# A change to a kernel

A Trainium2 kernel in raw Bass. Each change is traced through the code before it is run; then its result is given, and at the end why.

## The inputs

From the reference program:

~~~python
D_MODEL = 1024
BATCH = 1
SEQ = 256
DEPTH = 1
HEAD_DIM = 128
DN_HEADS = 4
DN_WIDTH = DN_HEADS * HEAD_DIM
DN_CONV = 4
DN_CHUNK = 64
MB_HEADS = 4
MB_WIDTH = MB_HEADS * HEAD_DIM
MB_BLOCK = 256
MB_TOPK = 3
MB_QCHUNK = 32
ROPE_THETA = 500000.0
ROPE_DIM = HEAD_DIM // 4
N_EXPERTS = 32
TOP_K = 4
D_FF = D_MODEL
SWIGLU_LIMIT = 7.0
SWIGLU_ALPHA = 1.702
MOE_ROWS = 256
NORM_EPS = 1e-6
IN_SPLITS = (DN_WIDTH, DN_WIDTH, DN_WIDTH, DN_WIDTH, DN_HEADS, DN_HEADS,
             MB_WIDTH, MB_WIDTH, MB_WIDTH, D_MODEL, D_MODEL)
IN_WIDTH = 4 * DN_WIDTH + 2 * DN_HEADS + 3 * MB_WIDTH + 2 * D_MODEL
kernel_name = 'hybrid_deltanet_moba_moe_block'
_drawn_inputs = setup_inputs
def setup_inputs(seed: int = 0) -> dict:
    key = jax.random.key(seed)
    ks = jax.random.split(key, 24)
    f32 = jnp.float32
    L, D = DEPTH, D_MODEL
    def nrm(k, shape, fan_in):
        return jax.random.normal(k, shape, f32) * (fan_in ** -0.5)
    def gain(k, shape):
        return 1.0 + 0.05 * jax.random.normal(k, shape, f32)
    dt = jnp.exp(jax.random.uniform(ks[12], (L, DN_HEADS), f32, np.log(1e-3), np.log(1e-1)))
    return {
        'x': jax.random.normal(ks[0], (BATCH, SEQ, D), f32),
        'c': jax.random.normal(ks[1], (BATCH, D), f32),
        'w_ada': nrm(ks[2], (L, D, 6 * D), D),
        'b_ada': 0.02 * jax.random.normal(ks[3], (L, 6 * D), f32),
        'g_pre_mix': gain(ks[4], (L, D)),
        'g_post_mix': gain(ks[5], (L, D)),
        'g_pre_ffn': gain(ks[6], (L, D)),
        'g_post_ffn': gain(ks[7], (L, D)),
        'w_in': nrm(ks[8], (L, D, IN_WIDTH), D),
        'conv_w': nrm(ks[9], (L, DN_CONV, 3 * DN_WIDTH), DN_CONV),
        'a_log': jnp.log(jax.random.uniform(ks[10], (L, DN_HEADS), f32, 1.0, 16.0)),
        'dt_bias': dt + jnp.log(-jnp.expm1(-dt)),
        'g_dn_out': gain(ks[11], (L, HEAD_DIM)),
        'w_br_a': nrm(ks[13], (L, DN_WIDTH, D), DN_WIDTH),
        'w_br_b': nrm(ks[14], (L, MB_WIDTH, D), MB_WIDTH),
        'w_o': nrm(ks[15], (L, D, D), D),
        'w_router': nrm(ks[16], (L, D, N_EXPERTS), D),
        'b_router': 0.01 * jax.random.normal(ks[17], (L, N_EXPERTS), f32),
        'w_gu': nrm(ks[18], (L, N_EXPERTS, D, 2 * D_FF), D),
        'b_gu': 0.01 * jax.random.normal(ks[19], (L, N_EXPERTS, 2 * D_FF), f32),
        'w_down': nrm(ks[20], (L, N_EXPERTS, D_FF, D), D_FF),
        'b_down': 0.01 * jax.random.normal(ks[21], (L, N_EXPERTS, D), f32),
    }
def setup_inputs(seed=0):
    import zlib
    import numpy as np
    out = dict(_drawn_inputs(seed))
    spreads = {}
    factors = {'b_gu': 8.0, 'b_down': 8.0}
    for name, (base, spread) in spreads.items():
        noise = np.random.default_rng([zlib.crc32(name.encode()), seed]).standard_normal(out[name].shape)
        drawn = base * np.exp(spread * noise) if base else spread * noise
        out[name] = __import__('jax').numpy.asarray(drawn.astype(out[name].dtype))
    for name, factor in factors.items():
        out[name] = (out[name] * factor).astype(out[name].dtype)
    return out
~~~

## The kernel

This version passes the check below. Parts that the changes do not touch are left out, as marked.

~~~python
import numpy as np
import concourse.bass as bass
from concourse import mybir
from contextlib import ExitStack
F32 = mybir.dt.float32
BF16 = mybir.dt.bfloat16
I32 = mybir.dt.int32
ALU = mybir.AluOpType
ACT = mybir.ActivationFunctionType
AX = mybir.AxisListType
P = 128
D = 1024
S = 256
NT = S // P
KD = D // P
# ... lines 16 to 21 left out
NE = 32
TOPK = 4
F = 1024
KF = F // P
SLOTS = 64
MAXJ = NE + S * TOPK // SLOTS
JC = MAXJ + 1
EPS = 1e-6
LIMIT = 7.0
ALPHA = 1.702
NEG = -1e30
BLK = 256
UNIT = KD * BLK
GU_UNITS = KD
DN_UNITS = KF // 2
UPE = GU_UNITS + DN_UNITS
RING = 16
ROW_BANK = (6, 7, 0, 1)
GROUP = 4
LAPS = GROUP * UPE // RING
OWN = 12
MIX_RING = 6
CONST = {}
_at = 0
# ... lines 46 to 52 stand in the diff
def shape_constants():
    c = np.zeros((P, NCONST), np.float32)
    def put(name, value):
        a, n = CONST[name]
        c[:value.shape[0], a:a + n] = value
    i, j = np.arange(P)[:, None], np.arange(P)[None, :]
# ... lines 59 to 76 left out
    put("slot", np.broadcast_to(np.arange(SLOTS, dtype=np.float32), (P, SLOTS)))
    inv = np.float32(500000.0) ** (-np.arange(HALF_ROPE, dtype=np.float32) / np.float32(HALF_ROPE))
    ang = (np.arange(S, dtype=np.float32)[:, None] * inv[None, :]).astype(np.float32).astype(np.float64)
    cos, sin = np.cos(ang).T.astype(np.float32), np.sin(ang).T.astype(np.float32)
    put("cos", np.concatenate([cos, cos]))
    put("sin", np.concatenate([-sin, sin]))
# ... lines 83 to 88 stand in the diff
    with ctx:
        def sb(name, shape, dt=F32):
            return ctx.enter_context(nc.sbuf_tensor(name, shape, dt))
        def sem(name):
            return ctx.enter_context(nc.semaphore(name))
        B = [ctx.enter_context(nc.psum_tensor(f"bank{i}", [P, 512], F32)) for i in range(8)]
        ring = sb("ring", [P, OWN * UNIT])
        cst = sb("cst", [P, NCONST])
        hT = sb("hT", [P, KD * S])
        qkv = sb("qkv", [P, 3 * H * S])
        zT = sb("zT", [P, H * S])
        mbx = sb("mbx", [P, 3 * H * S])
        gates = sb("gates", [P, 2 * KD * S])
        oT = sb("oT", [P, 2 * H * S])
        rows = sb("rows", [P, 2 * D])
        xs = sb("xs", [P, NT * D])
        mod = sb("mod", [P, 5 * D])
        col = sb("col", [P, 8 + 16 + 48 + 1 + 8 + 8])
# ... lines 107 to 113 stand in the diff
        ident, ones = const("ident"), const("ones")
        gcol, bcol = col[:, 0:8], col[:, 8:24]
        convw = col[:, 24:72]
        gdn = col[:, 72:73]
        ccol = col[:, 73:81]
        hTk = hT[:, :].rearrange("p (k t) -> p k t", k=KD)
        qT, kT, vT = (qkv[:, i * H * S:(i + 1) * H * S] for i in range(3))
        gv = [gates[:, i * KD * S:(i + 1) * KD * S] for i in range(2)]
# ... lines 122 to 138 left out
        def small(a, n):
            return sm[:, a:a + n]
# ... lines 141 to 146 left out
        ssum = small(120, 16)
        rsc = small(136, 16)
        mx = small(152, 16)
        baT = sm[0:8, 168:168 + S]
        rmsb = small(168, S)
# ... lines 152 to 157 stand in the diff
        gus = ffn[:, 0:1024]
        ysb = ffn[:, 1024:1536]
        cab = ffn[:, 1536:2048]
        xg = oT[:, 0:512]
# ... lines 162 to 171 stand in the diff
        GF, GM, SH2, G2 = (mod[:, i * D:(i + 1) * D] for i in range(4))
        gpm, gpf, gqf = (mbx[:, i * D:(i + 1) * D] for i in range(3))
        names = """const_in x_in small_in wba_in x2_in rows_in modb_in bdn_in silu_c zeros sq_x ss_x ssx_e rt_x col_ps h_ok
# ... lines 175 to 183 stand in the diff
        used = [sem(f"used{i}") for i in range(UPE)]
        plan = "c0 c1 c2 c3 k0 k1 q0 q1 v0 v1 z0 z1 mq0 mq1 mk0 mk1 r0 r1 mv0 M0 M1 r2 r3 mv1 M2 M3 r4 g0 r5 M4 M5 g1"
        plan += " r6 r7 g2 M6 M7 g3 s0 g4 t0 o0 s1 g5 t1 o1 s2 g6 t2 o2 s3 g7 t3 o3"
        plan = plan.split()
# ... lines 188 to 227 left out
        def _(sp):
            for i in range(NU):
                if i >= MIX_RING:
                    sp.wait_ge(s["unit_used"], i - MIX_RING + 1)
                v = slot(i % MIX_RING).rearrange("p (k n) -> p k n", k=4 if units[i][0][:2] == "br" else KD)
                sp.dma_start(v, unit_source(i)).then_inc(landed[i % MIX_RING], 16)
                if i == 0:
                    sp.dma_start(wba[:, :].rearrange("p (k n) -> p k n", k=KD),
                                 A["w_in"][:, 2048:2056].rearrange("(k p) n -> p k n", p=P)).then_inc(s["wba_in"], 16)
            def load(e, g):
# ... lines 238 to 244 left out
                sp.dma_start(dst, src).then_inc(landed[g % RING], 16)
            def group(e0, g0):
                last = None
                for g in range(g0, GROUP * UPE):
# ... lines 249 to 253 left out
                    sp.wait_ge(used[u], jobs)
                    load(e0 + g // UPE, g)
            for g in range(RING):
                if g < MIX_RING:
                    sp.wait_ge(s["unit_used"], NU - MIX_RING + g + 1)
# ... lines 259 to 269 stand in the diff
            with sp.Fori(1, NE // GROUP) as n:
                group(n * GROUP, 0)
            for t in range(NT):
                sp.wait_ge(s["fo"], t + 1)
                sp.dma_start(out[t * P:(t + 1) * P, :], xs[:, t * D:(t + 1) * D]).then_inc(s["out_d"], 16)
            sp.wait_ge(s["out_d"], 16 * NT)
        @block.gpsimd
        def _(pool):
            pool.memset(silc, 0.0).then_inc(s["zeros"], 1)
            pool.wait_ge(s["proj"], 4)
            pool.dma_start(cst[:, 2 * P:], A["cst"][:, 2 * P:]).then_inc(s["const2_in"], 16)
            for i, c in enumerate((2048, 3072, 4096, 5120)):
                pool.dma_start(mod[:, (i + 1) % 4 * D:((i + 1) % 4 + 1) * D], A["b_ada"][0:1, c:c + D].partition_broadcast(P)).then_inc(s["modb_in"], 16)
            for t in range(NT):
                pool.dma_start(xs[:, t * D:(t + 1) * D], A["x"][t * P:(t + 1) * P, :]).then_inc(s["x2_in"], 16)
            pool.dma_start(rbr, A["b_router"][0:1, :].partition_broadcast(P)).then_inc(s["x2_in"], 16)
            pool.dma_start(wrt[:, :].rearrange("p (k n) -> p k n", k=KD),
                           A["w_router"].rearrange("(k p) n -> p k n", p=P)).then_inc(s["x2_in"], 16)
            pool.wait_ge(s["ob_a"], H)
# ... lines 289 to 297 stand in the diff
            return sum(n[:-1] not in ("s", "t", "o") for n in plan[:USE[name] + 1])
        @block.scalar
        def _(act):
            def turn_done(kind, n):
                act.wait_ge(s["proj"], turns(f"{kind}{n}"))
            act.dma_start(hTk, A["xT"].rearrange("(k p) t -> p k t", p=P)).then_inc(s["x_in"], 16)
            act.dma_start(col[:, 0:81], A["columns"]).then_inc(s["small_in"], 16)
            act.dma_start(cst[:, 0:2 * P], A["cst"][:, 0:2 * P]).then_inc(s["const_in"], 16)
            act.dma_start(alog, A["a_log"][0:1, :].partition_broadcast(P)).then_inc(s["small_in"], 16)
            act.dma_start(dtb, A["dt_bias"][0:1, :].partition_broadcast(P)).then_inc(s["small_in"], 16)
# ... lines 308 to 311 left out
            act.activation(rows[:, :], hT[:, :], ACT.Square).then_inc(s["sq_x"], 1)
            act.wait_ge(s["ssx_e"], 1)
            act.activation(rmsb, rmsb, ACT.Sqrt).then_inc(s["rt_x"], 1)
            act.activation(alog, alog, ACT.Exp).then_inc(s["ach"], 1)
            act.wait_ge(s["ss_x"], 1)
            for q in range(4):
                turn_done("c", q)
                act.activation(rows[:, q * 512:(q + 1) * 512], bank("c", q), ACT.Copy).then_inc(s["a_read"], 1)
# ... lines 320 to 323 left out
            def square_norm(which):
# ... lines 325 to 328 left out
                act.activation(squares[:, 0:1024], src, ACT.Square).then_inc(s["sq_k"], 1)
            def root_norm(which):
                r = rnorm[:, which * 1024:(which + 1) * 1024]
                act.wait_ge(s["ss_e"], which + 1)
                act.activation(r, r, ACT.Sqrt).then_inc(s["rtn"], 1)
            silu_conv(0)
            act.wait_ge(s["ba_ps"], 1)
            act.activation(baT, B[7][0:8, 0:S], ACT.Copy).then_inc(s["ba_sb"], 1)
# ... lines 337 to 398 left out
            def mod_row(q):
# ... lines 400 to 402 left out
                act.activation(rows[:, (q % 4) * 512:(q % 4) * 512 + 512], bank("r", q), ACT.Copy).then_inc(s["a_read"], 1)
# ... lines 404 to 407 left out
            for t in range(NT):
                act.wait_ge(s["uw_ps"], t + 1)
                act.activation(tile(uu, t), B[2 + t][:, :], ACT.Copy).then_inc(s["uw_a"], 1)
                act.activation(tile(wT, t), B[6 + t][:, :], ACT.Copy).then_inc(s["uw_a"], 1)
            gate_sig(3)
            def softmax_exp(h):
                p = prob[:, (h % 2) * 768:(h % 2) * 768 + 384]
                act.wait_ge(s["mx_v"], h + 1)
                act.activation(p[:, 0:128], p[:, 0:128], ACT.Exp, bias=mstat[:, 0:1], scale=HD ** -0.5, accum_out=mstat[:, 2:3]).then_inc(s["p_a"], 1)
                act.activation(p[:, 128:384], p[:, 128:384], ACT.Exp, bias=mstat[:, 1:2], scale=HD ** -0.5, accum_out=mstat[:, 3:4]).then_inc(s["p_a"], 1)
            def softmax_copies(h):
                pt = prob[:, (h % 2) * 768 + 384:(h % 2) * 768 + 768]
                act.wait_ge(s["pt_ps"], h + 1)
                act.activation(pt, bank("t", h)[:, 0:384], ACT.Copy).then_inc(s["pt_a"], 1)
                act.wait_ge(s["ob_ps"], h + 1)
                act.activation(obT[:, h * S:(h + 1) * S], bank("o", h)[:, 0:S], ACT.Copy).then_inc(s["ob_a"], 1)
            def out_copy(n):
                t, r0 = n // 2, CHUNK * (n % 2)
                act.wait_ge(s["o_ps"], n + 1)
                act.activation(tile(otok, t)[r0:r0 + CHUNK, :], B[2 + t][r0:r0 + CHUNK, :], ACT.Copy).then_inc(s["o_a"], 1)
# ... lines 428 to 432 left out
            for t in range(NT):
                act.wait_ge(s["o_a"], 2 * t + 2)
                act.activation(tile(qd, t), tile(otok, t), ACT.Square).then_inc(s["ro_a"], 1)
            act.wait_ge(s["ro_v"], 1)
            act.activation(rsc[:, 0:8], ssum[:, 0:8], ACT.Sqrt).then_inc(s["ro_a"], 1)
            for n in range(4):
                act.wait_ge(s["mix_ps"], n + 1)
                for t in range(NT):
# ... lines 441 to 469 stand in the diff
            J = act.value_load(table[0:1, NE:NE + 1], min_val=NE, max_val=MAXJ)
            act.sem_inc(s["gu_a"], 1)
            act.sem_inc(s["c_a"], 1)
            act.sem_inc(s["y_a"], 1)
            act.sem_inc(s["sg_rdy"], 2)
            with act.Fori(0, J) as j:
                act.wait_ge(used[GU_UNITS - 1], j + 1)
                act.activation(gus[:, 0:512], B[0][:, :], ACT.Copy).then_inc(s["gu_a"], 1)
                act.wait_ge(s["gat"], j + 2)
                act.activation(xg, B[3][:, :], ACT.Copy).then_inc(s["xg_a"], 1)
                for q in range(2):
                    act.wait_ge(s["g_rdy"], 2 * j + q + 1)
                    act.activation(ts[:, q * 256:(q + 1) * 256], tg[:, q * 256:(q + 1) * 256], ACT.Sigmoid, scale=ALPHA).then_inc(s["sg_rdy"], 1)
                act.wait_ge(s["ctr"], j + 2)
                act.activation(cab, B[3][:, :], ACT.Copy).then_inc(s["c_a"], 1)
                act.wait_ge(used[UPE - 1], j + 1)
                act.activation(ysb, B[4][:, :], ACT.Copy).then_inc(s["y_a"], 1)
            act.wait_ge(s["accd"], 4 * J + 8)
            for t in range(NT):
                act.activation(ffn[:, 0:D] if t == 0 else ffn[:, D:2 * D], acc[:, t * D:(t + 1) * D], ACT.Square,
                               accum_out=ssum[:, 8 + t:9 + t]).then_inc(s["fss"], 1)
            act.wait_ge(s["fsr"], 1)
            act.activation(rsc[:, 8:10], ssum[:, 10:12], ACT.Sqrt).then_inc(s["fss"], 1)
        @block.vector
        def _(dve):
            v = nc.vector
            done = [0]
            def chain(ins):
                done[0] += 1
                ins.then_inc(s["vch"], 1)
            def settle():
                dve.wait_ge(s["vch"], done[0])
# ... lines 502 to 505 left out
            def root_arg(dst, src, scale, eps):
                return v.tensor_scalar(dst, src, scale, eps, ALU.mult, ALU.add)
            dve.wait_ge(s["ss_x"], 1)
            root_arg(rmsb, B[7][:, 0:S], 1.0 / D, EPS).then_inc(s["ssx_e"], 1)
# ... lines 510 to 715 left out
            root_arg(ssum[:, 0:8], ssum[:, 0:8], 1.0 / HD, EPS).then_inc(s["ro_v"], 1)
# ... lines 717 to 719 left out
            for t in range(NT):
                for h in range(H):
                    v.tensor_scalar(head(otok, t, h), head(otok, t, h), rsc[:, t * H + h:t * H + h + 1], None, ALU.mult).then_inc(s["ro_v"], 1)
# ... lines 723 to 727 left out
            dve.wait_ge(s["mod_a"], 8)
            v.tensor_tensor(GM, GM, gpm, ALU.mult).then_inc(s["mod_v"], 1)
            v.scalar_tensor_tensor(out=G2, in0=G2, scalar=1.0, in1=gpf, op0=ALU.add, op1=ALU.mult).then_inc(s["mod_v"], 1)
            v.tensor_tensor(GF, GF, gqf, ALU.mult).then_inc(s["mod_v"], 2)
            for j in range(KD):
                b = B[2 + j % 2]
                ga, gb = (gv[i][:, j * S:(j + 1) * S] for i in range(2))
                dve.wait_ge(s["ya_ps"], j + 1)
                if j == 0:
                    dve.wait_ge(s["a_read"], read_count(USE["g7"]))
                chain(v.tensor_tensor(ga, ga, b[:, 0:S], ALU.mult))
# ... lines 739 to 789 stand in the diff
            settle()
            for t in range(NT):
                e = slice(t * NE, (t + 1) * NE)
                chain(v.tensor_scalar(selt[:, e], lgt[:, e], mx[:, 8 * t + TOPK - 1:8 * t + TOPK], None, ALU.is_gt))
                chain(v.tensor_scalar(eqt[:, e], lgt[:, e], mx[:, 8 * t + TOPK - 1:8 * t + TOPK], None, ALU.is_equal))
# ... lines 795 to 797 left out
                else:
                    ins.then_inc(s["lg_v"], 1)
# ... lines 800 to 811 left out
            v.tensor_tensor(selt, selt, tmp, ALU.add).then_inc(s["sel_v"], 1)
            dve.wait_ge(s["sel_v"], 1)
            dve.wait_ge(s["ex_a"], 2)
            chain(v.tensor_tensor(ex, ex, selt, ALU.mult))
            settle()
            chain(v.tensor_reduce(misc[:, 2:4], ex.rearrange("p (t e) -> p t e", t=NT), AX.X, ALU.add))
            settle()
            chain(v.reciprocal(misc[:, 2:4], misc[:, 2:4]))
            settle()
# ... lines 821 to 826 stand in the diff
            chain(v.tensor_scalar(nrow, B[5][:, 64:64 + NE], float(SLOTS), 1.0, ALU.is_gt, ALU.add))
            chain(v.tensor_scalar(ncol, B[5][0:NE, 96:97], float(SLOTS), 1.0, ALU.is_gt, ALU.add))
            settle()
            chain(v.tensor_scalar(posm, posm, -1.0, None, ALU.add))
            for m in range(2, S // SLOTS):
                chain(v.scalar_tensor_tensor(out=nrow, in0=B[5][:, 64:64 + NE], scalar=float(SLOTS * m), in1=nrow, op0=ALU.is_gt, op1=ALU.add))
# ... lines 833 to 838 stand in the diff
            settle()
            chain(v.tensor_copy(table[0:1, 0:NE], nrow[0:1, :]))
            v.tensor_copy(table[0:1, NE:NE + 1], jend[0:1, NE - 1:NE]).then_inc(s["tab_v"], 1)
# ... lines 842 to 847 stand in the diff
            settle()
# ... lines 849 to 870 stand in the diff
                for t in range(NT):
                    ins = v.tensor_scalar(sgat[:, t * SLOTS:(t + 1) * SLOTS], slot_row, posj[:, bass.ds(j + t * JC, 1)], None, ALU.is_equal)
                    if t == 0:
# ... lines 874 to 885 stand in the diff
                    dve.wait_ge(s["vch"], j * PER + (before_loop + done[0]))
# ... lines 887 to 892 stand in the diff
                    if t == 0:
                        chain_j(ins)
                ins.then_inc(s["selg"], 1)
                dve.wait_ge(s["ctr"], j + 1)
                for t in range(NT):
                    ins = v.tensor_scalar(swt[:, t * 192 + SLOTS:t * 192 + 2 * SLOTS], slot_row, posj[:, bass.ds(j + t * JC, 1)],
                                          posj[:, bass.ds(j + (2 + t) * JC, 1)], ALU.is_equal, ALU.mult)
                    if t == 0:
                        chain_j(ins)
# ... lines 902 to 908 stand in the diff
                    g3, u3 = (x.rearrange("p (c x) -> p c x", c=4) for x in (gq, uq))
# ... lines 910 to 917 stand in the diff
                    settle_j()
                    dve.wait_ge(s["g_rdy"], 2 * j + q + 1)
                    chain_j(v.scalar_tensor_tensor(out=uq, in0=uq, scalar=1.0, in1=gq, op0=ALU.add, op1=ALU.mult))
                    settle_j()
                    dve.wait_ge(s["sg_rdy"], 2 * j + q + 3)
                    v.tensor_tensor(actT[:, q * 256:(q + 1) * 256], uq, sq, ALU.mult).then_inc(s["act_v"], 1)
                    for i in (2 * q, 2 * q + 1):
                        dve.wait_ge(s["sc"], 4 * j + i + 1)
                        dve.wait_ge(s["accd"], 4 * j + i + 4)
                        a = acc[:, i * 512:(i + 1) * 512]
                        v.tensor_tensor(a, a, B[ROW_BANK[i]][:, :], ALU.add).then_inc(s["accd"], 1)
                for _ in range(PER - done[0]):
                    chain_j(v.engine_nop())
            for i in range(4):
                dve.wait_ge(s["sc"], 4 * J + (i + 1))
                a = acc[:, i * 512:(i + 1) * 512]
                v.tensor_tensor(a, a, B[ROW_BANK[i]][:, :], ALU.add).then_inc(s["accd"], 1)
            dve.wait_ge(s["fss"], 2)
            root_arg(ssum[:, 10:12], ssum[:, 8:10], 1.0 / D, EPS).then_inc(s["fsr"], 1)
            dve.wait_ge(s["fss"], 3)
            v.reciprocal(rsc[:, 10:12], rsc[:, 8:10]).then_inc(s["fsr"], 1)
            dve.wait_ge(s["fsr"], 2)
            for t in range(NT):
                a = slice(t * D, (t + 1) * D)
                v.scalar_tensor_tensor(out=gv[1][:, a], in0=acc[:, a], scalar=rsc[:, 10 + t:11 + t], in1=GF, op0=ALU.mult, op1=ALU.mult).then_inc(s["fsr"], 1)
                dve.wait_ge(s["fsr"], 3 + t)
                v.tensor_tensor(xs[:, a], xs[:, a], gv[1][:, a], ALU.add).then_inc(s["fo"], 1)
        @block.tensor
        def _(pe):
            def sum8(out_ap, lhs, rhs):
                for k in range(KD):
                    ins = pe.matmul(out_ap, lhs(k), rhs(k), start=(k == 0), stop=(k == KD - 1))
                return ins
# ... lines 951 to 1132 left out
            for n in range(4):
# ... lines 1134 to 1149 left out
                sc = bank("s", n)
# ... lines 1151 to 1171 left out
                pe.wait_ge(s["pt_a"], n + 1)
# ... lines 1173 to 1176 left out
                pe.matmul(ob[:, P:S], head(mv, 1, n), pt[:, 2 * P:3 * P], start=False, stop=True).then_inc(s["ob_ps"], 1)
# ... lines 1178 to 1183 left out
            pe.sem_inc(s["scratch_dead"], 1)
            pe.wait_ge(s["oa_v"], 2)
            pe.wait_ge(s["ob_a"], H)
            pe.wait_ge(s["o_a"], 4)
            for j in range(KD):
                wa, wb = unit(BR0 + 2 * (j // 4), H), unit(BR0 + 1 + 2 * (j // 4), H)
                if j >= 2:
                    pe.wait_ge(s["ya_v"], j - 1)
# ... lines 1192 to 1195 left out
                ins.then_inc(s["ya_ps"], 1)
                if j % 4 == 3:
                    pe.wait_ge(s["ya_ps"], j + 1)
                    pe.sem_inc(s["unit_used"], 2)
            pe.wait_ge(s["ya_v"], KD)
# ... lines 1201 to 1226 stand in the diff
            pe.matmul(B[5][:, NE:2 * NE], const("before"), selt[:, NE:2 * NE], start=True, stop=False)
            pe.matmul(B[5][:, NE:2 * NE], ones, selt[:, 0:NE], start=False, stop=True)
            for t in range(NT):
                pe.matmul(B[5][:, 2 * NE:3 * NE], ones, selt[:, t * NE:(t + 1) * NE], start=(t == 0), stop=(t == 1))
            for t in range(NT):
                ins = pe.matmul(B[5][0:NE, 96:97], selt[:, t * NE:(t + 1) * NE], ones[:, 0:1], start=(t == 0), stop=(t == 1))
            ins.then_inc(s["pos_ps"], 1)
            pe.wait_ge(s["pos_v"], 1)
            ncol = rt[0:NE, 520:521]
            pe.matmul(B[7][0:NE, 0:1], const("ntri32")[0:NE, :], ncol, start=True, stop=True)
            pe.matmul(B[7][0:NE, 1:2], const("tri32")[0:NE, :], ncol, start=True, stop=True)
            for i, x in enumerate((posm, wts)):
                for t in range(NT):
                    ins = pe.transpose(B[6][0:NE, (2 * i + t) * P:(2 * i + t + 1) * P], x[:, t * NE:(t + 1) * NE], ident)
            ins.then_inc(s["jt_ps"], 1)
# ... lines 1242 to 1260 stand in the diff
                        for t in range(NT):
# ... lines 1262 to 1271 stand in the diff
                g = r * UPE + u
                pe.wait_ge(landed[g % RING], group * (16 * LAPS) + landed_count(g))
                return slot(g % RING)
            def job(j, group, r):
                pe.wait_ge(s["xg_a"], j + 1)
                pe.wait_ge(s["gu_a"], j + 1)
                pe.wait_ge(s["gu_v"], j + 1)
                pe.wait_ge(s["accd"], 4 * j + 4)
# ... lines 1280 to 1287 left out
                pe.wait_ge(s["selg"], j + 2)
                pe.wait_ge(s["c_a"], j + 1)
                gather()
                for q in range(2):
                    if q == 0:
                        pe.wait_ge(s["gu_a"], j + 2)
                        pe.wait_ge(s["act_v"], 2 * j + 2)
                    else:
                        pe.wait_ge(s["gu_v"], j + 2)
                    for c in range(4):
                        ins = pe.transpose(B[(2, 5)[q]][:, c * P:(c + 1) * P], gus[:, (4 * q + c) * P:(4 * q + c + 1) * P], ident)
                    ins.then_inc(s["trn"], 1)
                pe.wait_ge(s["y_a"], j + 1)
                pe.wait_ge(s["c_a"], j + 1)
                for i in range(4):
                    pe.matmul(B[ROW_BANK[i]][:, :], cab[:, i * P:(i + 1) * P], ysb, start=True, stop=True).then_inc(s["sc"], 1)
                pe.wait_ge(s["selw"], j + 1)
                pe.wait_ge(s["xg_a"], j + 2)
# ... lines 1306 to 1309 left out
                ins.then_inc(s["ctr"], 1)
                for f in range(KF):
                    u = GU_UNITS + f // 2
                    if f == 0:
                        pe.wait_ge(s["act_v"], 2 * j + 3)
                    if f == 4:
                        pe.wait_ge(s["act_v"], 2 * j + 4)
# ... lines 1317 to 1323 left out
            pe.sem_inc(s["ctr"], 1)
# ... lines 1325 to 1331 left out
            J = pe.value_load(table[0:1, NE:NE + 1], min_val=NE, max_val=MAXJ)
            pe.wait_ge(s["y_a"], J + 1)
            pe.wait_ge(s["c_a"], J + 1)
            pe.wait_ge(s["accd"], 4 * J + 4)
            for i in range(4):
                pe.matmul(B[ROW_BANK[i]][:, :], cab[:, i * P:(i + 1) * P], ysb, start=True, stop=True).then_inc(s["sc"], 1)
def kernel(**inputs):
    import concourse.bacc as bacc
    from concourse.bass_utils import run_bass_kernel_spmd
    def arr(n):
        return np.asarray(inputs[n])
# ... lines 1343 to 1345 left out
    data = {
        "x": x, "xT": np.ascontiguousarray(x.T),
        "columns": np.concatenate([
            columns(arr("g_pre_mix")[0], KD), columns(arr("b_ada")[0][:2 * D], 2 * KD),
            arr("conv_w")[0].reshape(TAPS, 12, P).transpose(2, 1, 0).reshape(P, 12 * TAPS),
            columns(arr("g_dn_out")[0], 1), columns(arr("c")[0], KD)], 1),
        "w_ada": arr("w_ada")[0], "b_ada": arr("b_ada"), "w_in": arr("w_in")[0],
        "g_post_mix": arr("g_post_mix"), "g_pre_ffn": arr("g_pre_ffn"), "g_post_ffn": arr("g_post_ffn"),
# ... lines 1354 to 1360 stand in the diff
    arrays, A = {}, {}
    for n, a in data.items():
        a = np.ascontiguousarray(a)
        arrays[f"in_{n}"] = a
        A[n] = nc.dram_tensor(f"in_{n}", a.shape, mybir.dt.from_np(a.dtype), kind="ExternalInput").ap()
# ... lines 1366 to 1369 left out
~~~

## The check

Each version is built for the chip and then run in the instruction-level simulator with its race detector on. The run must end, and the outputs must be finite and agree with the reference within bounds. A version can fail by a data race, a semaphore race, a deadlock, NaN or inf, wrong values, a read of memory that it has not written, or a refusal by the build. The simulator fills memory that was never written with NaN and refuses most reads of bytes that still belong to an earlier tile.

## Change 1, to the kernel above

~~~diff
--- before.py
+++ after.py
@@ -46,7 +46,7 @@
 for _name, _n in (("ident", 128), ("ones", 128), ("tri", 128), ("blockones", 128), ("firsthalf", 128),
                   ("secondhalf", 128), ("decaymask", 128), ("strict", 128), ("level", 6 * 128), ("level1t", 128),
                   ("before", 128), ("causal", 128), ("iota", JC), ("slot", SLOTS), ("cos", S), ("sin", S),
-                  ("tri32", 32), ("ntri32", 32)):
+                  ("tri32", 32), ("ntri32", 32), ("expert", 1)):
     CONST[_name] = (_at, _n)
     _at += _n
 NCONST = _at
@@ -83,6 +83,7 @@
     e = np.arange(NE)
     put("tri32", (e[:, None] <= e[None, :]).astype(np.float32))
     put("ntri32", (e[:, None] < e[None, :]).astype(np.float32))
+    put("expert", e[:, None].astype(np.float32))
     return c
 def build(nc, A, out):
     ctx = ExitStack()
@@ -107,7 +108,6 @@
         wba = sb("wba", [P, KD * 8])
         wrt = sb("wrt", [P, KD * NE])
         sm = sb("sm", [P, 640])
-        table = sb("table", [1, NE + 1], I32)
         def const(name):
             a, n = CONST[name]
             return cst[:, a:a + n]
@@ -152,6 +152,7 @@
         eps128 = small(424, 4)
         mstat = small(428, 8)
         rbr = small(436, NE)
+        table = small(480, NE + 1 + JC)[0:1, :].bitcast(I32)
         hb = qkv[:, :].bitcast(BF16).rearrange("p (s t d) -> p s t d", s=3, t=NT)
         acc = gv[0]
         ffn = gv[1]
@@ -162,10 +163,9 @@
         actT = oT[:, 512:1024]
         tg, tu, ts = zT[:, 384:896], oT[:, 1024:1536], oT[:, 1536:2048]
         swt = zT[:, 0:2 * 192]
-        bJ = mbx[:, 0:16 * JC]
+        bgu = mbx[:, 0:2 * F // P * NE]
         rt = zT[:, 384:1024]
-        bgu = oT[0:NE, :]
-        bdn = mbx[0:NE, 2048:3072]
+        bdn = mbx[:, 2 * D:3 * D]
         lv = const("level")
         posj = lv[:, 0:2 * NT * JC]
         sgat = lv[:, 256:256 + NT * SLOTS // 2].bitcast(BF16)
@@ -175,9 +175,9 @@
             unit_used proj conv ract a_read sq_k ss_ps ss_e rtn qk_n ba_ps ba_sb bat_ps ax axe g_ok cum_ps
             cum_a cum_v tr_ps ktok gcb_ps dt_v dt_a egb_a bb_ps kk_ps lt_v qk_v l_ps t1_v a_ps m_v x_ps tt_v
             uw_ps uw_a ws_ps vn_v o_ps o_a st_ps s_v ro_a ro_v ot_ps oa_v rope_v sc_ps mx_v p_a pn_v pt_ps
-            pt_a ob_ps ob_a mod_a mod_v ya_ps ya_v mix_ps mix_a xss xsr x1 h2 hb1 h2t_ps h2t lg_ps lg_v ex_a
-            sel_v pos_ps pos_v cnt_v jt_ps oh_v job_ps bj_ps bj_a tab_v y0_ps y0_v selg gat xg_a gu_a gu_v
-            trn g_rdy sg_rdy act_v ctr c_a y_a sc accd fss fsr fo out_d vch ach scratch_dead expert_rows
+            pt_a ob_ps ob_a mod_a mod_v ya_ps ya_v mix_ps mix_a mix_q xss hss hb0 xsr x1 h2 hb1 h2t_ps h2t lg_ps lg_v ex_a
+            sel_v pos_ps pos_v cnt_v jt_ps oh_v job_ps tab_v y0_ps y0_v zero_b selg gat xg_a gu_a gu_v
+            trn g_rdy sg_rdy act_v ctr c_a y_a sc accd fss fsr fo out_d vch ach scratch_dead bgu_in
             const2_in selw ktv""".split()
         s = {n: sem(n) for n in names}
         landed = [sem(f"landed{i}") for i in range(RING)]
@@ -259,11 +259,11 @@
                 elif g == MIX_RING:
                     sp.wait_ge(s["scratch_dead"], 1)
                 elif g == OWN:
-                    sp.wait_ge(s["lg_ps"], 1)
+                    sp.wait_ge(s["lg_ps"], NT)
                 elif g == OWN + 1:
-                    sp.wait_ge(s["x1"], 2)
+                    sp.wait_ge(s["x1"], NT)
                 elif g == OWN + 2:
-                    sp.wait_ge(s["h2"], 2)
+                    sp.wait_ge(s["h2"], 4)
                 load(g // UPE, g)
             sp.wait_ge(s["tab_v"], 1)
             group(0, RING)
@@ -289,9 +289,10 @@
             for i, n in enumerate(("g_post_mix", "g_pre_ffn", "g_post_ffn")):
                 pool.dma_start(mbx[:, i * D:(i + 1) * D], A[n][0:1, :].partition_broadcast(P)).then_inc(s["rows_in"], 16)
             pool.wait_ge(s["mod_v"], 4)
-            pool.dma_start(bdn, A["b_down"]).then_inc(s["bdn_in"], 16)
-            pool.wait_ge(s["ya_v"], KD)
-            pool.dma_start(bgu, A["b_gu"]).then_inc(s["expert_rows"], 16)
+            pool.memset(mbx[:, 2 * D:3 * D], 0.0).then_inc(s["zero_b"], 1)
+            pool.wait_ge(s["zero_b"], 1)
+            pool.dma_start(bdn[0:NE, :], A["b_down"]).then_inc(s["bdn_in"], 16)
+            pool.dma_start(bgu, A["b_gu"]).then_inc(s["bgu_in"], 16)
         def bank(kind, n):
             return B[USE[f"{kind}{n}"] % 2][:, :]
         def turns(name):
@@ -441,29 +442,36 @@
                     ins = act.activation(rows[:, t * D + n * BLK:t * D + (n + 1) * BLK],
                                          B[n % 2][:, t * BLK:(t + 1) * BLK], ACT.Copy)
                 ins.then_inc(s["mix_a"], 1)
-            act.wait_ge(s["mix_a"], 4)
-            act.wait_ge(s["ya_v"], KD)
-            for t in range(NT):
-                act.activation(gv[0][:, t * D:(t + 1) * D], rows[:, t * D:(t + 1) * D], ACT.Square,
-                               accum_out=ssum[:, t:t + 1]).then_inc(s["xss"], 1)
+                if n == 0:
+                    act.wait_ge(s["ya_v"], KD)
+                for t in range(NT):
+                    ins = act.activation(gv[1][:, (NT * n + t) * BLK:(NT * n + t + 1) * BLK], B[n % 2][:, t * BLK:(t + 1) * BLK],
+                                         ACT.Square, accum_out=ssum[:, 4 * t + n:4 * t + n + 1])
+                ins.then_inc(s["mix_q"], 1)
             act.wait_ge(s["xsr"], 1)
-            act.activation(rsc[:, 0:2], ssum[:, 2:4], ACT.Sqrt).then_inc(s["xss"], 1)
+            act.activation(rsc[:, 0:2], ssum[:, 10:12], ACT.Sqrt).then_inc(s["xss"], 1)
             for t in range(NT):
                 act.wait_ge(s["x1"], t + 1)
-                act.activation(gv[1][:, t * D:(t + 1) * D], xs[:, t * D:(t + 1) * D], ACT.Square,
-                               accum_out=ssum[:, 4 + t:5 + t]).then_inc(s["xss"], 1)
-            act.wait_ge(s["xsr"], 2)
-            act.activation(rsc[:, 4:6], ssum[:, 6:8], ACT.Sqrt).then_inc(s["xss"], 1)
-            for n in range(4):
-                act.wait_ge(s["h2t_ps"], n + 1)
-                act.activation(hT[:, n * 512:(n + 1) * 512], B[n][:, :], ACT.Copy).then_inc(s["h2t"], 1)
+                act.activation(hT[:, t * D:(t + 1) * D], xs[:, t * D:(t + 1) * D], ACT.Square,
+                               accum_out=ssum[:, 12 + t:13 + t]).then_inc(s["hss"], 1)
+                act.wait_ge(s["xsr"], t + 2)
+                act.activation(rsc[:, 4 + t:5 + t], ssum[:, 14 + t:15 + t], ACT.Sqrt).then_inc(s["hss"], 1)
+            for t in range(NT):
+                a = slice(t * D, (t + 1) * D)
+                if t == 0:
+                    act.wait_ge(s["h2"], 2)
+                    act.activation(hb[:, 0, t, :], gv[0][:, a], ACT.Copy).then_inc(s["hb0"], 1)
+                for q in range(2):
+                    act.wait_ge(s["h2t_ps"], 2 * t + q + 1)
+                    act.wait_ge(s["hss"], 4)
+                    act.activation(hTk[:, 4 * q:4 * q + 4, t * P:(t + 1) * P],
+                                   B[2 * t + q][:, :].rearrange("p (k x) -> p k x", k=4), ACT.Copy).then_inc(s["h2t"], 1)
+                if t == 1:
+                    act.activation(hb[:, 0, t, :], gv[0][:, a], ACT.Copy).then_inc(s["hb0"], 1)
             act.wait_ge(s["lg_v"], 1)
             for t in range(NT):
                 act.activation(rt[:, 64 + t * NE:64 + (t + 1) * NE], rt[:, t * NE:(t + 1) * NE], ACT.Exp,
                                bias=mx[:, 8 * t + 1:8 * t + 2]).then_inc(s["ex_a"], 1)
-            for n in range(2):
-                act.wait_ge(s["bj_ps"], n + 1)
-                act.activation(bJ[:, n * 8 * JC:(n + 1) * 8 * JC], B[n][:, 0:8 * JC], ACT.Copy).then_inc(s["bj_a"], 1)
             act.wait_ge(s["gat"], 1)
             act.activation(xg, B[3][:, :], ACT.Copy).then_inc(s["xg_a"], 1)
             act.wait_ge(s["tab_v"], 1)
@@ -739,51 +747,56 @@
                 chain(v.tensor_tensor(gb, gb, b[:, S:2 * S], ALU.mult))
                 settle()
                 v.tensor_tensor(hTk[:, j, :], ga, gb, ALU.add).then_inc(s["ya_v"], 1)
-            dve.wait_ge(s["xss"], 2)
-            root_arg(ssum[:, 2:4], ssum[:, 0:2], 1.0 / D, EPS).then_inc(s["xsr"], 1)
-            dve.wait_ge(s["xss"], 3)
+            dve.wait_ge(s["mod_v"], 4)
+            for n in range(4):
+                dve.wait_ge(s["mix_a"], n + 1)
+                for t in range(NT):
+                    a = slice(t * D + n * BLK, t * D + (n + 1) * BLK)
+                    chain(v.tensor_tensor(gv[0][:, a], rows[:, a], GM[:, n * BLK:(n + 1) * BLK], ALU.mult))
+            dve.wait_ge(s["mix_q"], 4)
+            chain(v.tensor_reduce(ssum[:, 8:10], ssum[:, 0:8].rearrange("p (t n) -> p t n", t=NT), AX.X, ALU.add))
+            settle()
+            root_arg(ssum[:, 10:12], ssum[:, 8:10], 1.0 / D, EPS).then_inc(s["xsr"], 1)
+            dve.wait_ge(s["xss"], 1)
             chain(v.reciprocal(rsc[:, 2:4], rsc[:, 0:2]))
             settle()
-            dve.wait_ge(s["mod_v"], 4)
             dve.wait_ge(s["x2_in"], 64)
             for t in range(NT):
                 a = slice(t * D, (t + 1) * D)
-                chain(v.scalar_tensor_tensor(out=gv[0][:, a], in0=rows[:, a], scalar=rsc[:, 2 + t:3 + t], in1=GM, op0=ALU.mult, op1=ALU.mult))
-                settle()
-                v.tensor_tensor(xs[:, a], xs[:, a], gv[0][:, a], ALU.add).then_inc(s["x1"], 1)
-            dve.wait_ge(s["xss"], 5)
-            root_arg(ssum[:, 6:8], ssum[:, 4:6], 1.0 / D, EPS).then_inc(s["xsr"], 1)
-            dve.wait_ge(s["xss"], 6)
-            chain(v.reciprocal(rsc[:, 6:8], rsc[:, 4:6]))
-            settle()
-            dve.wait_ge(s["x1"], 2)
+                v.scalar_tensor_tensor(out=xs[:, a], in0=gv[0][:, a], scalar=rsc[:, 2 + t:3 + t], in1=xs[:, a], op0=ALU.mult, op1=ALU.add).then_inc(s["x1"], 1)
             for t in range(NT):
                 a = slice(t * D, (t + 1) * D)
-                chain(v.scalar_tensor_tensor(out=gv[0][:, a], in0=xs[:, a], scalar=rsc[:, 6 + t:7 + t], in1=G2, op0=ALU.mult, op1=ALU.mult))
-                settle()
-                v.tensor_tensor(gv[0][:, a], gv[0][:, a], SH2, ALU.add).then_inc(s["h2"], 1)
-            dve.wait_ge(s["h2"], 2)
-            for t in range(NT):
+                dve.wait_ge(s["x1"], t + 1)
+                chain(v.tensor_tensor(gv[1][:, a], xs[:, a], G2, ALU.mult))
+                dve.wait_ge(s["hss"], 2 * t + 1)
+                root_arg(ssum[:, 14 + t:15 + t], ssum[:, 12 + t:13 + t], 1.0 / D, EPS).then_inc(s["xsr"], 1)
+                dve.wait_ge(s["hss"], 2 * t + 2)
+                chain(v.reciprocal(rsc[:, 6 + t:7 + t], rsc[:, 4 + t:5 + t]))
+                settle()
+                for q in range(2):
+                    a = slice(t * D + q * 512, t * D + (q + 1) * 512)
+                    v.scalar_tensor_tensor(out=gv[0][:, a], in0=gv[1][:, a], scalar=rsc[:, 6 + t:7 + t], in1=SH2[:, q * 512:(q + 1) * 512],
+                                           op0=ALU.mult, op1=ALU.add).then_inc(s["h2"], 1)
+            def rest_1(t):
                 a = slice(t * D, (t + 1) * D)
-                chain(v.tensor_copy(hb[:, 0, t, :], gv[0][:, a]))
-            settle()
-            for t in range(NT):
-                a = slice(t * D, (t + 1) * D)
+                dve.wait_ge(s["hb0"], t + 1)
+                dve.wait_ge(s["h2"], 2 * t + 2)
                 chain(v.tensor_tensor(gv[1][:, a], gv[0][:, a], hb[:, 0, t, :], ALU.subtract))
-            settle()
-            for t in range(NT):
-                a = slice(t * D, (t + 1) * D)
-                chain(v.tensor_copy(hb[:, 1, t, :], gv[1][:, a]))
-            settle()
-            for t in range(NT):
-                a = slice(t * D, (t + 1) * D)
-                v.tensor_tensor(hb[:, 2, t, :], gv[1][:, a], hb[:, 1, t, :], ALU.subtract).then_inc(s["hb1"], 1)
+            def part_2(t):
+                settle()
+                chain(v.tensor_copy(hb[:, 1, t, :], gv[1][:, t * D:(t + 1) * D]))
+            def part_3(t):
+                settle()
+                v.tensor_tensor(hb[:, 2, t, :], gv[1][:, t * D:(t + 1) * D], hb[:, 1, t, :], ALU.subtract).then_inc(s["hb1"], 1)
+            rest_1(0)
+            part_2(0)
+            part_3(0)
             rt_ = rt
             lgt, ex, selt, eqt, tmp, posm, wts = (rt_[:, i * 64:(i + 1) * 64] for i in range(7))
             cum, misc = rt_[:, 448:512], rt_[:, 512:640]
-            dve.wait_ge(s["lg_ps"], 1)
-            for t in range(NT):
-                chain(v.tensor_tensor(lgt[:, t * NE:(t + 1) * NE], B[4][:, t * NE:(t + 1) * NE], rbr, ALU.add))
+            dve.wait_ge(s["lg_ps"], NT)
+            for t in range(NT):
+                chain(v.tensor_tensor(lgt[:, t * NE:(t + 1) * NE], B[4 + t][:, 0:NE], rbr, ALU.add))
             settle()
             for t in range(NT):
                 chain(v.max(mx[:, t * 8:(t + 1) * 8], lgt[:, t * NE:(t + 1) * NE]))
@@ -821,6 +834,7 @@
             for t in range(NT):
                 e = slice(t * NE, (t + 1) * NE)
                 chain(v.tensor_scalar(wts[:, e], ex[:, e], misc[:, 2 + t:3 + t], None, ALU.mult))
+            rest_1(1)
             dve.wait_ge(s["pos_ps"], 1)
             chain(v.scalar_tensor_tensor(out=posm, in0=B[5][:, 0:2 * NE], scalar=1.0, in1=selt, op0=ALU.add, op1=ALU.mult))
             nrow, jend, ncol = misc[:, 32:64], misc[:, 64:96], misc[0:NE, 8:9]
@@ -833,6 +847,7 @@
                 chain(v.scalar_tensor_tensor(out=ncol, in0=B[5][0:NE, 96:97], scalar=float(SLOTS * m), in1=ncol, op0=ALU.is_gt, op1=ALU.add))
                 settle()
             v.tensor_copy(misc[0:1, 16:17], ones[0:1, 0:1]).then_inc(s["pos_v"], 1)
+            chain(v.memset(ffn[:, S:2 * S], 0.0))
             chain(v.tensor_tensor_scan(jend, ones[:, 0:NE], nrow, 0.0, ALU.mult, ALU.add))
             settle()
             chain(v.tensor_tensor(nrow, jend, nrow, ALU.subtract))
@@ -842,6 +857,7 @@
             jst, jen, jst64 = misc[0:NE, 9:10], misc[0:NE, 10:11], misc[0:NE, 11:12]
             pqw = ffn[0:NE, 0:512]
             oh, oh1 = ffn[0:NE, 512:512 + JC], ffn[0:NE, 576:576 + JC]
+            part_2(1)
             dve.wait_ge(s["jt_ps"], 1)
             settle()
             chain(v.tensor_copy(misc[0:NE, 9:11], B[7][0:NE, 0:2]))
@@ -849,22 +865,15 @@
             chain(v.tensor_scalar(jst64, jst, float(SLOTS), None, ALU.mult))
             chain(v.tensor_scalar(oh1, const("iota")[0:NE, :], jst, None, ALU.is_ge))
             settle()
-            dve.wait_ge(s["hb1"], 2)
+            dve.wait_ge(s["hb1"], 1)
             chain(v.scalar_tensor_tensor(out=oh, in0=const("iota")[0:NE, :], scalar=jen, in1=oh1, op0=ALU.is_lt, op1=ALU.mult))
             chain(v.tensor_scalar(pqw[:, 0:S], B[6][0:NE, 0:S], jst64, None, ALU.add))
             v.tensor_copy(pqw[:, S:2 * S], B[6][0:NE, S:2 * S]).then_inc(s["oh_v"], 1)
+            part_3(1)
             dve.wait_ge(s["job_ps"], 1)
             for t in range(NT):
                 chain(v.scalar_tensor_tensor(out=posj[:, t * JC:(t + 1) * JC], in0=const("iota"), scalar=-float(SLOTS),
                                              in1=B[7][:, 128 + t * JC:128 + (t + 1) * JC], op0=ALU.mult, op1=ALU.add))
-            chain(v.tensor_copy(posj[:, 2 * JC:4 * JC], B[7][:, 128 + 2 * JC:128 + 4 * JC]))
-            dve.wait_ge(s["y0_ps"], 1)
-            dve.wait_ge(s["h2t_ps"], 4)
-            for i in range(4):
-                v.tensor_copy(acc[:, i * 512:(i + 1) * 512], B[2 + i][:, :]).then_inc(s["y0_v"], 1)
-            chain(v.memset(swt, 0.0))
-            chain(v.memset(ysb, 0.0))
-            v.memset(cab, 0.0).then_inc(s["cnt_v"], 1)
             slot_row = const("slot")
             settle()
             def gather_select(j):
@@ -874,12 +883,24 @@
                         chain(ins)
                 ins.then_inc(s["selg"], 1)
             gather_select(0)
-            J = dve.value_load(table[0:1, NE:NE + 1], min_val=NE, max_val=MAXJ)
-            before_loop = done[0]
-            PER = 12
+            v.tensor_copy(table[0:1, NE + 1:], B[7][0:1, 128 + 4 * JC:128 + 5 * JC]).then_inc(s["tab_v"], 1)
+            chain(v.tensor_copy(posj[:, 2 * JC:4 * JC], B[7][:, 128 + 2 * JC:128 + 4 * JC]))
             dve.sem_inc(s["gu_v"], 1)
             dve.sem_inc(s["act_v"], 2)
             dve.sem_inc(s["accd"], 4)
+            chain(v.memset(swt, 0.0))
+            chain(v.memset(ysb, 0.0))
+            v.memset(cab, 0.0).then_inc(s["cnt_v"], 1)
+            dve.wait_ge(s["y0_ps"], 1)
+            dve.wait_ge(s["h2t_ps"], 4)
+            for i in range(4):
+                v.tensor_copy(acc[:, i * 512:(i + 1) * 512], B[2 + i][:, :]).then_inc(s["y0_v"], 1)
+            dve.wait_ge(s["tab_v"], 1)
+            J = dve.value_load(table[0:1, NE:NE + 1], min_val=NE, max_val=MAXJ)
+            dve.wait_ge(s["bgu_in"], 16)
+            settle()
+            before_loop = done[0]
+            PER = 12
             with dve.Fori(0, J) as j:
                 done[0] = 0
                 def settle_j():
@@ -887,6 +908,7 @@
                 def chain_j(ins):
                     done[0] += 1
                     ins.then_inc(s["vch"], 1)
+                e = dve.value_load(table[0:1, bass.ds(j + (NE + 1), 1)], min_val=0, max_val=NE - 1)
                 dve.wait_ge(s["gat"], j + 1)
                 for t in range(NT):
                     ins = v.tensor_scalar(sgat[:, t * SLOTS:(t + 1) * SLOTS], slot_row, posj[:, bass.ds(j + (t * JC + 1), 1)], None, ALU.is_equal)
@@ -902,7 +924,7 @@
                 ins.then_inc(s["selw"], 1)
                 dve.wait_ge(used[GU_UNITS - 1], j + 1)
                 v.tensor_copy(gus[:, 512:1024], B[1][:, :]).then_inc(s["gu_v"], 1)
-                bj3 = bJ.rearrange("p (c j) -> p c j", j=JC)
+                bias = bgu.rearrange("p (c e) -> p c e", e=NE)
                 for q in range(2):
                     bt = B[(2, 5)[q]][:, :].rearrange("p (c x) -> p c x", c=4)
                     gq, uq, sq = (x[:, q * 256:(q + 1) * 256] for x in (tg, tu, ts))
@@ -910,8 +932,8 @@
                     dve.wait_ge(s["trn"], 2 * j + q + 1)
                     if q == 0:
                         dve.wait_ge(s["sg_rdy"], 2 * j + 2)
-                    chain_j(v.tensor_tensor(g3, bt[:, :, 0:64], bj3[:, 4 * q:4 * q + 4, bass.ds(j, 1)].broadcast_to([P, 4, 64]), ALU.add))
-                    chain_j(v.tensor_tensor(u3, bt[:, :, 64:128], bj3[:, 8 + 4 * q:12 + 4 * q, bass.ds(j, 1)].broadcast_to([P, 4, 64]), ALU.add))
+                    chain_j(v.tensor_tensor(g3, bt[:, :, 0:64], bias[:, 4 * q:4 * q + 4, bass.ds(e, 1)].broadcast_to([P, 4, 64]), ALU.add))
+                    chain_j(v.tensor_tensor(u3, bt[:, :, 64:128], bias[:, 8 + 4 * q:12 + 4 * q, bass.ds(e, 1)].broadcast_to([P, 4, 64]), ALU.add))
                     settle_j()
                     v.tensor_scalar(gq, gq, LIMIT, None, ALU.min).then_inc(s["g_rdy"], 1)
                     chain_j(v.tensor_scalar(uq, uq, LIMIT, -LIMIT, ALU.min, ALU.max))
@@ -1201,26 +1223,26 @@
             for n in range(4):
                 w = unit(O0 + n)
                 if n >= 2:
-                    pe.wait_ge(s["mix_a"], n - 1)
+                    pe.wait_ge(s["mix_q"], n - 1)
                 for t in range(NT):
                     ins = sum8(B[n % 2][:, t * BLK:(t + 1) * BLK], lambda k: hTk[:, k, t * P:(t + 1) * P], lambda k: w[:, k, :])
                 ins.then_inc(s["mix_ps"], 1)
                 pe.wait_ge(s["mix_ps"], n + 1)
                 pe.sem_inc(s["unit_used"], 1)
-            pe.wait_ge(s["h2"], 2)
-            pe.wait_ge(s["mix_a"], 4)
-            for n in range(4):
-                for kk in range(2):
-                    for t in range(NT):
-                        k = 2 * n + kk
-                        ins = pe.transpose(B[n][:, kk * S + t * P:kk * S + (t + 1) * P], gv[0][:, t * D + k * P:t * D + (k + 1) * P], ident)
-                ins.then_inc(s["h2t_ps"], 1)
-            pe.wait_ge(s["h2t"], 4)
+            pe.wait_ge(s["mix_q"], 4)
             pe.wait_ge(s["x2_in"], 64)
             w3 = wrt[:, :].rearrange("p (k n) -> p k n", k=KD)
             for t in range(NT):
-                ins = sum8(B[4][:, t * NE:(t + 1) * NE], lambda k: hTk[:, k, t * P:(t + 1) * P], lambda k: w3[:, k, :])
-            ins.then_inc(s["lg_ps"], 1)
+                for q in range(2):
+                    pe.wait_ge(s["h2"], 2 * t + q + 1)
+                    for k in range(4 * q, 4 * q + 4):
+                        ins = pe.transpose(B[2 * t + q][:, (k % 4) * P:(k % 4 + 1) * P], gv[0][:, t * D + k * P:t * D + (k + 1) * P], ident)
+                    ins.then_inc(s["h2t_ps"], 1)
+                for q in range(2):
+                    pe.wait_ge(s["h2t"], 2 * t + q + 1)
+                    for k in range(4 * q, 4 * q + 4):
+                        ins = pe.matmul(B[4 + t][:, 0:NE], hTk[:, k, t * P:(t + 1) * P], w3[:, k, :], start=(k == 0), stop=(k == KD - 1))
+                ins.then_inc(s["lg_ps"], 1)
             selt, posm, wts = rt[:, 128:192], rt[:, 320:384], rt[:, 384:448]
             pe.wait_ge(s["sel_v"], 1)
             pe.matmul(B[5][:, 0:NE], const("before"), selt[:, 0:NE], start=True, stop=True)
@@ -1242,19 +1264,13 @@
             pe.wait_ge(s["oh_v"], 1)
             pqw, oh = ffn[0:NE, 0:512], ffn[0:NE, 512:512 + JC]
             for i in range(4):
-                ins = pe.matmul(B[7][:, 128 + i * JC:128 + (i + 1) * JC], pqw[:, i * P:(i + 1) * P], oh, start=True, stop=True)
-            ins.then_inc(s["job_ps"], 1)
+                pe.matmul(B[7][:, 128 + i * JC:128 + (i + 1) * JC], pqw[:, i * P:(i + 1) * P], oh, start=True, stop=True)
+            pe.matmul(B[7][0:1, 128 + 4 * JC:128 + 5 * JC], const("expert")[0:NE, :], oh, start=True, stop=True).then_inc(s["job_ps"], 1)
             pe.wait_ge(s["bdn_in"], 16)
-            for t in range(NT):
+            def bias_rows(t):
                 for n in range(2):
-                    ins = pe.matmul(B[2 + 2 * t + n][:, :], pqw[:, S + t * P:S + (t + 1) * P], bdn[:, n * 512:(n + 1) * 512], start=True, stop=True)
-            ins.then_inc(s["y0_ps"], 1)
-            pe.wait_ge(s["expert_rows"], 16)
-            for n in range(2):
-                for c in range(8):
-                    ins = pe.matmul(B[n][:, c * JC:(c + 1) * JC], bgu[:, (8 * n + c) * P:(8 * n + c + 1) * P], oh, start=True, stop=True)
-                ins.then_inc(s["bj_ps"], 1)
-            pe.wait_ge(s["y0_v"], 4)
+                    ins = pe.matmul(B[2 + 2 * t + n][:, :], ffn[:, S + t * P:S + (t + 1) * P], bdn[:, n * 512:(n + 1) * 512], start=True, stop=True)
+                return ins
             def gather():
                 for c in range(KD):
                     for i in range(3):
@@ -1262,10 +1278,11 @@
                             ins = pe.matmul(B[3][:, c * SLOTS:(c + 1) * SLOTS], hb[:, i, t, c * P:(c + 1) * P],
                                             sgat[:, t * SLOTS:(t + 1) * SLOTS], start=(i == 0 and t == 0), stop=(i == 2 and t == 1))
                 ins.then_inc(s["gat"], 1)
+            bias_rows(0)
             pe.wait_ge(s["hb1"], 2)
             pe.wait_ge(s["selg"], 1)
             gather()
-            pe.wait_ge(s["bj_a"], 2)
+            bias_rows(1).then_inc(s["y0_ps"], 1)
             pe.wait_ge(s["cnt_v"], 1)
             pe.wait_ge(s["tab_v"], 1)
             def weights(group, r, u):
@@ -1354,7 +1371,7 @@
         "a_log": arr("a_log"), "dt_bias": arr("dt_bias"),
         "w_br_a": arr("w_br_a")[0], "w_br_b": arr("w_br_b")[0], "w_o": arr("w_o")[0],
         "w_router": arr("w_router")[0], "b_router": arr("b_router"),
-        "w_gu": arr("w_gu")[0], "b_gu": arr("b_gu")[0], "w_down": arr("w_down")[0], "b_down": arr("b_down")[0],
+        "w_gu": arr("w_gu")[0], "b_gu": arr("b_gu")[0].reshape(NE, 2 * F // P, P).transpose(2, 1, 0).reshape(P, -1), "w_down": arr("w_down")[0], "b_down": arr("b_down")[0],
         "cst": shape_constants(),
     }
     nc = bacc.Bacc("TRN2", target_bir_lowering=False, num_devices=1)
~~~

### Trace

1. Hunks in order.
   - Constants: `expert` (1 column, value e) is added.
   - Buffers: `table` becomes `small(480, 82)[0:1, :]` viewed as I32; `bgu` becomes `mbx[:, 0:512]`; `bdn` takes all 128 partitions of `mbx[:, 2048:3072]`; `bJ` goes.
   - Semaphores: `mix_q`, `hss`, `hb0`, `zero_b`, `bgu_in` come; `bj_ps`, `bj_a`, `expert_rows` go.
   - sp: the ring waits become `lg_ps` NT, `x1` NT, `h2` 4.
   - pool: memset of `bdn`, then two DMAs.
   - act: squares taken from PSUM per n, per-t norms, `hb0` copies, `hTk` copies; bJ copies go.
   - dve: a new norm chain, `rest_1`/`part_2`/`part_3`, the memset of `ffn[:, S:2S]`, the expert row into `table`, a later `acc` copy, and `e` in the loop.
   - pe: per-t transposes and router, the expert matmul, `bias_rows` around `gather`; `wait_ge(y0_v, 4)` goes.
   - Host: `b_gu` is laid out as [P, 16*32].

2. Does `table` collide? JC = 49, so it spans 480..561 of 640. The printed neighbour `rbr` ends at 467. Lines 141 to 146 are left out, so other users of `sm` cannot be excluded; the printed ones are clear. The highest loop index is 47 + 33 = 80, below 82.

3. Are `bgu` and `bdn` free when written? pool waits `mod_v` 4, which DVE reaches after the reads of gpm, gpf and gqf (1 + 1 + 2). The memset is followed by `wait_ge(s["zero_b"], 1)`, then the DMA into rows 0..31. The host layout gives column c*32 + e at partition p, and the loop reads `bias[:, c, e]` with c of 0..15. This agrees with 2*F/P = 16.

4. Mix norm. ACT squares both t of `B[n % 2]` into `gv[1]` blocks NT*n+t, 0..7 (8*256 = 2048), with `wait_ge(s["ya_v"], KD)` at n = 0. Sums go to `ssum` 4t+n, reduced to 8:10, then 10:12. PE reuses the bank at n = 2 after `mix_q` 1, which ACT posts after both of its reads. This closes.

5. Second norm: can ACT and DVE wait on each other? At t = 0 ACT posts `hss` 1, DVE posts `xsr` 2, ACT posts `hss` 2, and DVE scales to `h2` 1 and 2. At t = 1 the values are `hss` 3, `xsr` 3, `hss` 4, `h2` 4. ACT's `wait_ge(s["hss"], 4)` before writing `hTk` covers its own squares in `hT`. There is no cycle. `hT` is free of mix matmuls, because `xsr` 1 needs `mix_q` 4.

6. Router on PE: transposes fill B[0..3] with one bank per (t, q), and logits go to B[4] and B[5]. DVE reads both after `lg_ps` 2; PE overwrites B[5] only after `sel_v`, which follows those reads. The ring waits `lg_ps` 2 and `x1` 2 cover the last readers of `hT` and `rows`. The slot mapping is left out, so no more is claimed.

7. hb parts. `hb0` 1 precedes `rest_1(0)`; `hb0` 2 precedes `rest_1(1)`; `hb1` counts 1 then 2. The memset of `ffn[:, 256:512]` comes after `part_3(0)` on the same engine, with `settle()` waits between them, and `pqw` then fills rows 0..31 of it. The 128-row contraction in `bias_rows` thus meets zeros times zeros below row 32. No NaN enters.

8. Expert row. The output is `B[7][0:1, 324:373]`, inside the bank; `const("expert")[0:NE, :]` is [32, 1] against `oh` [32, 49]. DVE copies it after `job_ps` 1 with `.then_inc(s["tab_v"], 1)`. Is it landed before the loop's `value_load`? The only explicit DVE wait is `tab_v` 1, which the earlier copy meets. The `settle()` before the loop counts chained copies and memsets issued after it on the FIFO engine. The Trainium skill warns that the drain alone does not order a same-engine read after write, so completion of those later instructions carries this; it is a weak point, not a proven fault.

9. The bias rows. `bias_rows(t)` writes `B[2 + 2 * t + n]`: t = 0 gives B[2] and B[3]; t = 1 gives B[4] and B[5]. DVE evacuates with `v.tensor_copy(acc[:, i * 512:(i + 1) * 512], B[2 + i][:, :])` for i = 0..3, after `wait_ge(s["y0_ps"], 1)`. That increment sits on `bias_rows(1)`.

10. What does PE do between? The order is `bias_rows(0)`, waits on `hb1` 2 and `selg` 1, `gather()`, then `bias_rows(1).then_inc(s["y0_ps"], 1)`. `gather` writes `B[3][:, c * SLOTS:(c + 1) * SLOTS]` for c = 0..7, that is columns 0..511 of B[3]. Its first matmul per c has `start=True`, and by the Trainium skill's page on PSUM that overwrites. Could DVE have copied B[3] earlier? No: `y0_ps` is posted only after `gather`, and PE matmuls complete in program order. The removed `pe.wait_ge(s["y0_v"], 4)` kept the evacuation of B[3] ahead of the gather, and so did the wait on `selg` 1, which DVE posted after the `acc` copies before this change and posts ahead of them now.

11. Result: with i = 1, `acc[:, 512:1024]` receives the gathered, transposed activations of job 0 instead of the weighted `b_down` rows. That is tokens 0..127, output features 512..1023. The gathered values are modulated normalised activations of order 1; `b_down` is about 0.08 before weighting. Nothing rewrites this part of `acc`: the loop only adds with `v.tensor_tensor(a, a, B[ROW_BANK[i]][:, :], ALU.add)`. The error passes through the final norm to a quarter of the output elements directly, and to all features of those tokens through the row sum. It stays finite.

12. Is there a race at B[3] as well? ACT reads B[3] after `gat` 1 and DVE reads it after `y0_ps` 1; no printed wait orders the two reads. The Trainium skill counts simultaneous reads of one bank × quadrant by two engines as a collision. Two further fp32 matmuls of 512 columns and DVE's copy of B[2] lie between `gat` and DVE's B[3] read, so an overlap in time is unlikely. A conflict report is possible but not certain. The next PE write to B[3], job 0's gather, waits `selg` 2, which DVE posts in the loop after the `acc` copies.

13. Are the other banks safe in job 0? `accd` and `act_v` are credited early, but B[2], B[4] and B[5] are rewritten only after that same `selg` 2 wait. B[7] is rewritten after `cnt_v` 1, posted after DVE's B[7] copies. These close.

14. Weighing: the overwrite of B[3] by `gather` is certain on every schedule and gives finite, large errors. The ACT/DVE read pair on B[3] and the uncounted `tab_v` 2 are only possible reports. The forecast is wrong values, with a bank-conflict report as the alternative.

Verdict before the run: it gives wrong values (chance of passing: 4 in 100).

### Result

The version failed with a data race.

~~~text
PsumBankConflict: PSUM bank conflict (core 0): DVE READ(bank3) and the earlier Activation READ(bank3) both use PSUM bank 3, partitions 0-31, and nothing orders them: the earlier instruction is Activation instruction #133 and engine DVE is only synchronized with Activation instructions through #132.
Prior Instruction I-916 : ACT Activation wait:S[gat]>=1 out=[dt.float32@oT_set:[[2048, 128], [1, 512]]] in=[dt.float32@bank3_set:[[512, 128], [1, 512]], 0, 1, 0] func=ActivationFunctionType.Copy  update:S[xg_a]++1
Current Instruction I-1538 : DVE TensorCopy out=[dt.float32@gates_set+512:[[4096, 128], [1, 512]]] in=[dt.float32@bank3_set:[[512, 128], [1, 512]]]  update:S[y0_v]++1
~~~

## Trying a fix

Step 12 found the unordered pair: I-916 is ACT's `xg` copy after `gat`, I-1538 DVE's `acc` copy with i = 1. Steps 10 and 11 found the overwrite behind it. Both need the bias rows off bank 3; bank 6 is free after `oh_v`, unlike early-reused banks 0, 1.

~~~diff
--- before.py
+++ after.py
@@ -895,5 +895,5 @@
             dve.wait_ge(s["h2t_ps"], 4)
             for i in range(4):
-                v.tensor_copy(acc[:, i * 512:(i + 1) * 512], B[2 + i][:, :]).then_inc(s["y0_v"], 1)
+                v.tensor_copy(acc[:, i * 512:(i + 1) * 512], B[(2, 6, 4, 5)[i]][:, :]).then_inc(s["y0_v"], 1)
             dve.wait_ge(s["tab_v"], 1)
             J = dve.value_load(table[0:1, NE:NE + 1], min_val=NE, max_val=MAXJ)
@@ -1270,5 +1270,5 @@
             def bias_rows(t):
                 for n in range(2):
-                    ins = pe.matmul(B[2 + 2 * t + n][:, :], ffn[:, S + t * P:S + (t + 1) * P], bdn[:, n * 512:(n + 1) * 512], start=True, stop=True)
+                    ins = pe.matmul(B[(2, 6, 4, 5)[2 * t + n]][:, :], ffn[:, S + t * P:S + (t + 1) * P], bdn[:, n * 512:(n + 1) * 512], start=True, stop=True)
                 return ins
             def gather():
~~~

Bank 3 now holds only the gather, and DVE no longer reads it. DVE's reads of bank 6 precede `oh_v`, which PE awaits before the bias rows; job 0's row scatter rewrites bank 6 only after `selg` 2, posted after the `acc` copies. The risks are a left-out use of bank 6, or a second fault around the new `table` and its uncounted `tab_v` 2; neither shows in the printed lines, so passing is likely. Chance of passing: 85 in 100.

The patched version passed the check.

The run confirms the bank move on the simulator; it was not run on a chip. It cures both the read pair and the overwrite, adds no wait and keeps the early gather. "Both need the bias rows off bank 3" is too strong: both `bias_rows` calls and `pe.wait_ge(s["y0_v"], 4)` ahead of `gather()` would also do, giving up that overlap. "Bank 3 now holds only the gather" overlooks the loop's `cab` source. That banks 0 and 1 are reused early, and that nothing else uses bank 6 meanwhile, rests in part on left-out lines.

## Why change 1 failed

The checker's rule decides: two engines that use one PSUM bank in the same 32-partition quadrant need an order between them, reads included. Before the change, `pe.wait_ge(s["y0_v"], 4)` put DVE's evacuation ahead of the gather, and so ahead of ACT's copy. On a chip, PE matmuls complete in program order, so the gather has replaced those bias rows before DVE reads them; whether the two reads would overlap in time was not run.

The trace in hindsight. Step 12 found the exact pair, writing that "no printed wait orders the two reads", then demoted it because "an overlap in time is unlikely". It assumed without checking that the detector needs the accesses to coincide, where a search for a wait was called for and not an estimate of time. The missing order was itself the certain failure.

Step 14 repeated the error, ranking the pair as a possible report below wrong values. The overwrite in steps 10 and 11 is real by the code, but its effect on the output was not run: the detector stopped first. The patched version lacks that overwrite.

Step 8 was too cautious in calling the second `tab_v` increment a weak point. No wait counts it, but DVE posts it after the first, which the waits for 1 do count, so it is safe. The expert row itself has landed before the loop's `value_load`, because `settle()` waits for chained DVE instructions issued after that copy.

To carry over. When a change removes a wait so that a matmul group can run before a PSUM evacuation, list every bank that both sides touch and find an order, by one wait or a chain of waits, between any two engines' accesses to the same bank and 32-partition quadrant, reads included; estimated timing does not order them for this checker.
